# A change to a kernel

A Trainium2 kernel in raw Bass. Each change is traced through the code before it is run; then its result is given, and at the end why.

## The inputs

From the reference program:

~~~python
D_MODEL = 1024
BATCH = 1
SEQ = 512
DEPTH = 2
GRID_W = 64
CTX_LEN = 256
ROPE_THETA = 10000.0
RMS_EPS = 1e-6
GLA_HEADS = 4
GLA_DK = 64
GLA_DV = 128
GLA_RANK = 16
GLA_TAU = 16.0
GLA_CHUNK = 64
SWA_HEADS = 8
SWA_KV_HEADS = 2
SWA_HD = 64
WINDOW = 128
SWA_BLOCK = WINDOW
MLA_HEADS = 8
MLA_Q_RANK = 512
MLA_KV_RANK = 256
MLA_NOPE = 128
MLA_ROPE = 64
MLA_V = 128
MLA_BLOCK = 128
MLA_SCALE = (MLA_NOPE + MLA_ROPE) ** -0.5
N_EXPERTS = 64
TOP_K = 8
N_GROUPS = 8
TOPK_GROUPS = 4
D_EXPERT = 256
D_SHARED = 256
ROUTED_SCALE = 2.5
MOE_BLOCK = 128
EVEN_SPLITS = (GLA_HEADS * GLA_DK, GLA_HEADS * GLA_DK, GLA_HEADS * GLA_DV, GLA_HEADS * GLA_DV, GLA_RANK, GLA_RANK, SWA_HEADS * SWA_HD, SWA_KV_HEADS * SWA_HD, SWA_KV_HEADS * SWA_HD)
EVEN_IN = sum(EVEN_SPLITS)
EVEN_OUT = GLA_HEADS * GLA_DV + SWA_HEADS * SWA_HD
ODD_SPLITS = (MLA_Q_RANK, MLA_KV_RANK, MLA_ROPE)
ODD_IN = sum(ODD_SPLITS)
ODD_OUT = MLA_HEADS * MLA_V
N_EVEN = (DEPTH + 1) // 2
N_ODD = DEPTH // 2
~~~

The reference program's inputs, by name, type and shape:

~~~text
x: float32 [1, 512, 1024]
c: float32 [1, 1024]
ctx: float32 [1, 256, 1024]
c_ctx: float32 [1024]
w_mod: float32 [2, 1024, 6144]
b_mod: float32 [2, 6144]
g_mix_pre: float32 [2, 1024]
g_mix_post: float32 [2, 1024]
g_ffn_pre: float32 [2, 1024]
g_ffn_post: float32 [2, 1024]
w_in_e: float32 [1, 1024, 2336]
gla_wa2: float32 [1, 2, 16, 256]
gla_ba: float32 [1, 2, 256]
gla_norm: float32 [1, 128]
swa_sink: float32 [1, 8]
w_out_e: float32 [1, 1024, 1024]
w_in_o: float32 [1, 1024, 832]
mla_q_norm: float32 [1, 512]
mla_kv_norm: float32 [1, 256]
w_uq: float32 [1, 512, 1536]
w_ukv: float32 [1, 256, 2048]
w_out_o: float32 [1, 1024, 1024]
w_router: float32 [2, 1024, 64]
b_router: float32 [2, 64]
w_exp_gate: float32 [2, 64, 1024, 256]
w_exp_up: float32 [2, 64, 1024, 256]
w_exp_down: float32 [2, 64, 256, 1024]
w_sh_gate: float32 [2, 1024, 256]
w_sh_up: float32 [2, 1024, 256]
w_sh_down: float32 [2, 256, 1024]
~~~

## The kernel

This version passes the check below. Parts that the changes do not touch are left out, as marked.

~~~python
from contextlib import ExitStack
import numpy as np
import concourse.bass as bass
from concourse import mybir
F32 = mybir.dt.float32
I32 = mybir.dt.int32
ALU = mybir.AluOpType
ACT = mybir.ActivationFunctionType
AX = mybir.AxisListType.X
P = 128
D = 1024
KD = D // P
NCTX, NLAT = 256, 512
# ... lines 14 to 47 left out
class Phase:
# ... lines 49 to 60 left out
    def ps(self, name, shape, dt=F32):
        return self.stack.enter_context(self.nc.psum_tensor(self.tag + name, shape, dt))
# ... lines 63 to 88 left out
def start(tr):
    nc, dr = tr.nc, tr.dram
    halves, top = (slice(0, KD // 2), slice(KD // 2, KD)), (slice(0, 2), slice(SUB, SUB + 2))
    with Phase(nc) as ph:
# ... lines 93 to 95 left out
        rows = ph.sb("rows", [P, 2, 512])
        acc = [[ph.ps(f"acc{i}{b}", [P, 512]) for b in range(2)] for i in range(2)]
        turned = ph.ps("turned", [P, 2, KD, 2])
# ... lines 99 to 104 left out
        with ph.block() as block:
# ... lines 106 to 133 left out
            def _(pe):
                pe.wait_ge(silu_done, 1)
                def turn_rows(i):
                    pe.wait_ge(rows_done, 2 * i + 2)
                    for b in range(2):
                        for k in range(KD):
                            mm = nc.tensor.matmul(turned[b * SUB:(b + 1) * SUB, i, k, :], rows[top[b], i, k:512:KD],
# ... lines 141 to 154 left out
            def _(dve):
                nc.vector.memset(tr.eps[:], EPS).then_inc(filled, 1)
                nc.vector.memset(tr.ones[:], 1.0)
                nc.vector.memset(tr.slot_row[:, :, MAXBLK:MAXBLK + 8], QUADS * T)
                nc.vector.memset(tr.blocks[:], 0)
                for i in range(2):
                    dve.wait_ge(mod_done, i + 1)
                    for b in range(2):
                        nc.vector.tensor_copy(rows[top[b], i, :], acc[i][b][top[b], :]).then_inc(rows_done, 1)
# ... lines 164 to 168 left out
def pre_columns(dve, tr, layer, m, bcol, gcol, biased, raw=None):
# ... lines 170 to 178 left out
class ModulationEnd:
    def __init__(self, tr, ph):
        self.tr, self.nc = tr, tr.nc
# ... lines 182 to 184 left out
        self.rows = [ph.sb(f"mod_rows{i}", [P, 4, 2, KD]) for i in range(DEPTH)]
# ... lines 186 to 188 left out
    def sync(self, sp):
# ... lines 190 to 192 left out
        for layer in range(DEPTH):
            for s in range(2 - layer):
                sp.wait_ge(self.rows_done, 4 * (n // 4 + 1))
                for i in range(4):
                    sp.dma_start(self.tr.mod_row[layer, i, s, :].rearrange("(p k) -> p k", k=KD),
                                 self.rows[layer][:, i, s, :]).then_inc(self.stored, 16)
                    n += 1
        sp.wait_ge(self.stored, 16 * n)
    def vector(self, dve):
        n = 0
        for layer in range(DEPTH):
            at = 2 * layer
# ... lines 205 to 208 left out
            for s in range(2 - layer):
                self.nc.vector.tensor_tensor(mv[:, s, at:at + 4], mv[:, s, at:at + 4], bv[:, at:at + 4, :], ALU.add) \
# ... lines 211 to 213 left out
                gate_a, shift_f, scale_f, gate_f = (mv[:, s, at + i, :] for i in range(4))
                r = self.rows[layer]
                self.nc.vector.tensor_tensor(r[:, 0, s, :], gate_a, gv[:, 1, :], ALU.mult).then_inc(self.rows_done, 1)
                self.nc.vector.scalar_tensor_tensor(r[:, 1, s, :], scale_f, 1.0, gv[:, 2, :], ALU.add, ALU.mult) \
                    .then_inc(self.rows_done, 1)
                self.nc.vector.tensor_copy(r[:, 2, s, :], shift_f).then_inc(self.rows_done, 1)
                self.nc.vector.tensor_tensor(r[:, 3, s, :], gate_f, gv[:, 3, :], ALU.mult).then_inc(self.rows_done, 1)
def norm_transpose(tr, layer, uT, load_ahead):
    nc = tr.nc
    with Phase(nc) as ph:
        xn = [ph.sb(f"xn{i}", [P, D]) for i in range(2)]
        pt = [ph.ps(f"pt{i}", [P, 4, P]) for i in range(4)]
        scaled, turned, placed = ph.sem("scaled"), ph.sem("turned"), ph.sem("placed")
        placed_v = ph.sem("placed_v")
        with ph.block() as block:
            @block.sync
            def _(sp):
                load_ahead(sp)
            @block.scalar
            def _(act):
                for t in range(NT):
                    s = 1 if t < CT else 0
                    act.wait_ge(turned, 2 * t + 2)
                    for k in range(4, 8):
                        nc.scalar.activation(uT[:, k, t * P:(t + 1) * P], pt[(2 * t + 1) % 4][:, k - 4, :],
                                             ACT.Identity, bias=tr.pre_shift[:, layer, k, s:s + 1],
                                             scale=tr.pre_scale[:, layer, k, s:s + 1]).then_inc(placed, 1)
            @block.vector
            def _(dve):
                def scale(t):
                    if t >= 2:
                        dve.wait_ge(turned, 2 * (t - 1))
                    nc.vector.tensor_scalar(xn[t % 2][:], tr.h[:, t, :], tr.h_rs[:, t:t + 1], None, ALU.mult) \
                        .then_inc(scaled, 1)
                scale(0)
                for t in range(NT):
                    if t + 1 < NT:
                        scale(t + 1)
                    s = 1 if t < CT else 0
                    dve.wait_ge(turned, 2 * t + 1)
                    for k in range(4):
                        nc.vector.tensor_scalar(uT[:, k, t * P:(t + 1) * P], pt[(2 * t) % 4][:, k, :],
                                                tr.pre_scale[:, layer, k, s:s + 1], tr.pre_shift[:, layer, k, s:s + 1],
                                                ALU.mult, ALU.add).then_inc(placed_v, 1)
            @block.tensor
            def _(pe):
                for t in range(NT):
                    pe.wait_ge(scaled, t + 1)
                    for half in range(2):
                        if t >= 2:
                            pe.wait_ge(placed if half else placed_v, 4 * (t - 1))
                        for k in range(4):
                            mm = nc.tensor.transpose(pt[(2 * t + half) % 4][:, k, :],
                                                     xn[t % 2][:, half * 4 + k:D:KD], tr.ident[:])
                        mm.then_inc(turned, 1)
class Drains:
    def __init__(self, engines):
        self.engines = engines
    def count(self, n, engine):
        return sum(e == engine for e in self.engines[:n])
EVEN_GROUPS = [(Q0, V0), (SQ0, SK0), (SK0, EVEN_IN), (V0, G0), (G0, A0)]
def load_group(eng, tr, w, w_loaded, g):
    w_dram = tr.dram["w_in_e"][0].rearrange("(p k) n -> p k n", k=KD)
    a, b = EVEN_GROUPS[g]
    if g == 2:
        eng.dma_start(w[0][:, :, 0:b - a], w_dram[:, :, a:b]).then_inc(w_loaded[0], 16)
        eng.dma_start(w[0][:, :, b - a:b - a + 2 * GRANK], w_dram[:, :, A0:SQ0]).then_inc(w_loaded[0], 16)
    else:
        eng.dma_start(w[g % 2][:, :, 0:b - a], w_dram[:, :, a:b]).then_inc(w_loaded[g % 2], 16)
def even_project(tr, uT, qkT, aT, sqT, skT, v, gs, sv, spare, decays, w, w_loaded):
    nc, dr = tr.nc, tr.dram
    HALF = T // 2
    GROUPS = EVEN_GROUPS
    jobs = []
    jobs += [(0, "qk", i, hf) for i in range(4) for hf in range(2)]
    jobs += [(1, "sq", i, hf) for i in range(4) for hf in range(2)]
    jobs += [(2, "sk", 0, hf) for hf in range(2)]
    jobs += [(2, "sv", 0, t) for t in range(NT)]
    jobs += [(3, "v", 0, t) for t in range(NT)]
    jobs += [(3, "a", 0, hf) for hf in range(2)]
# ... lines 294 to 300 stand in the diff
    last_item = [max(m for m, (i, _) in enumerate(items) if i == j) + 1 for j in range(len(slices))]
    slots = len(jobs) - 3
    in_slot = [[m for m in range(len(items)) if m // 2 * slots // (len(items) // 2) == n] for n in range(len(jobs))]
    ROWS = 8
    loads = [1, 1, 3, 2, 4]
    last_of = [max(n for n, j in enumerate(jobs) if j[0] == g) + 1 for g in range(len(GROUPS))]
    with Phase(nc) as ph:
        ph.adopt(w_loaded)
        bank = [ph.ps(f"bank{i}", [P, 512]) for i in range(NB)]
        product, read_dve, read_act = ph.sem("product"), ph.sem("read_dve"), ph.sem("read_act")
        wm = [decays[:, i * KD * MC:(i + 1) * KD * MC].rearrange("p (k n) -> p k n", n=MC) for i in range(MBUF - 2)]
# ... lines 312 to 318 stand in the diff
        copied, stored = ph.sem("mod_copied"), [ph.sem(f"mod_stored{i}") for i in range(ROWS)]
        def target(kind, i, x):
            cols = slice(x * HALF, (x + 1) * HALF)
            if kind == "qk":
                return qkT[:, i, cols], P, HALF
            if kind == "a":
                return aT[:, cols], 2 * GRANK, HALF
            if kind == "sq":
                return sqT[:, i, cols], P, HALF
            if kind == "sk":
                return None, P, HALF
            if kind == "sv":
                return sv[:, x, :], P, SKV * SHD + 2 * GRANK
            return (v if kind == "v" else gs)[:, x, :], P, GH * GDV
        with ph.block() as block:
            @block.sync
            def _(sp):
                for m, (i, s) in enumerate(items):
                    layer, n = slices[i]
                    sp.wait_ge(copied, m + 1)
                    sp.dma_start(tr.mod_raw[layer, s:s + 1, n * MC:(n + 1) * MC],
                                 rows[m % 2 * SUB:m % 2 * SUB + 1, m // 2 % ROWS, :]).then_inc(stored[m // 2 % ROWS], 16)
                for q in range(ROWS):
                    sp.wait_ge(stored[q], 16 * sum(m // 2 % ROWS == q for m in range(len(items))))
            @block.gpsimd
            def _(pool):
                for i, (layer, n) in enumerate(slices):
                    if i >= MBUF:
                        pool.wait_ge(part_done, last_item[i - MBUF])
                    pool.dma_start(wm[i % MBUF], dr["w_mod"][layer].rearrange("(p k) n -> p k n", k=KD)
                                   [:, :, n * MC:(n + 1) * MC]).then_inc(wm_loaded[i % MBUF], 16)
            @block.tensor
            def _(pe):
                for n, (g, kind, i, x) in enumerate(jobs):
                    wt = w[g % 2]
                    if n == 0 or jobs[n - 1][0] != g:
                        pe.wait_ge(w_loaded[g % 2], 16 * loads[g])
                    if n >= NB:
                        e = engines[n - NB]
                        pe.wait_ge(read_dve if e == "dve" else read_act, drains.count(n - NB + 1, e))
                    _, m, cnt = target(kind, i, x)
                    o = bank[n % NB][0:m, 0:cnt]
                    if kind == "a":
                        pe.wait_ge(read_act, last_of[2])
                        for t in range(NT // 2):
                            mm = nc.tensor.transpose(o[:, t * P:(t + 1) * P], sv[:, x * (NT // 2) + t, SKV * SHD:], tr.ident[:])
                    for k in range(KD) if kind != "a" else ():
                        if kind in ("qk", "sq", "sk"):
                            rhs = uT[:, k, x * HALF:(x + 1) * HALF]
                            lhs = wt[:, k, i * P:(i + 1) * P]
                        else:
                            lhs = uT[:, k, x * P:(x + 1) * P]
                            rhs = wt[:, k, P:P + cnt] if kind == "sv" else wt[:, k, 0:cnt]
                        mm = nc.tensor.matmul(o, lhs, rhs, start=(k == 0), stop=(k == KD - 1))
                    mm.then_inc(product, 1)
                    for m in in_slot[n - 1] if n else []:
                        pe.wait_ge(part_done, in_slot[n - 1][-1] + 1)
# ... lines 376 to 382 stand in the diff
                for n, (g, kind, i, x) in enumerate(jobs):
                    pair = in_slot[n]
                    for m in pair:
                        sl = items[m][0]
                        dve.wait_ge(wm_loaded[sl % MBUF], 16 * (sl // MBUF + 1))
                        if m >= ABUF:
                            dve.wait_ge(reduced, m - ABUF + 1)
                    for two, k in [(pair[i:i + 2], k) for i in range(0, len(pair), 2) for k in range(KD)]:
                        for m in two:
                            sl, s = items[m]
                            acc, c = part[m % ABUF][:], tr.silu_c[:, k, s:s + 1]
                            if k == 0:
                                ins = nc.vector.tensor_scalar(acc, wm[sl % MBUF][:, k, :], c, None, ALU.mult)
                            else:
                                dve.wait_ge(term, m // 2 * 2 * (KD - 1) + 2 * (k - 1) + m % 2 + 1)
                                ins = nc.vector.scalar_tensor_tensor(acc, wm[sl % MBUF][:, k, :], c, acc,
                                                                     ALU.mult, ALU.add)
                            ins.then_inc(term if k < KD - 1 else part_done, 1)
                    if engines[n] == "dve":
                        dst, m, cnt = target(kind, i, x)
                        dve.wait_ge(product, n + 1)
                        nc.vector.tensor_copy(dst, bank[n % NB][0:m, 0:cnt]).then_inc(read_dve, 1)
            @block.scalar
            def _(act):
                for n, (g, kind, i, x) in enumerate(jobs):
                    for later in range(2, len(GROUPS)):
                        if n == last_of[later - 2]:
                            act.wait_ge(product, n)
                            load_group(act, tr, w, w_loaded, later)
                    if engines[n] == "act":
                        dst, m, cnt = target(kind, i, x)
                        act.wait_ge(product, n + 1)
                        if kind == "sk":
                            cols = slice(x * HALF, (x + 1) * HALF)
                            nc.scalar.copy(skT[0:SHD, 0, cols], bank[n % NB][0:SHD, 0:cnt])
                            nc.scalar.copy(skT[SHD:P, 1, cols], bank[n % NB][SHD:P, 0:cnt]).then_inc(read_act, 1)
                            act.wait_ge(read_act, n + 1)
                            act.dma_start(skT[SHD:P, 0, cols], skT[0:SHD, 0, cols]).then_inc(doubled, 16)
                            act.dma_start(skT[0:SHD, 1, cols], skT[SHD:P, 1, cols]).then_inc(doubled, 16)
                            dst = None
                        if dst is not None:
                            nc.scalar.activation(dst, bank[n % NB][0:m, 0:cnt], ACT.Silu if kind == "g" else ACT.Copy) \
                                .then_inc(read_act, 1)
                    for m in in_slot[n - 1] if n else []:
                        act.wait_ge(reduced, m + 1)
# ... lines 428 to 434 stand in the diff
def gla_states(tr, spare, qa, qb, kb, v, carry, sm, load_ahead):
    nc = tr.nc
    with Phase(nc) as ph:
        kbt = spare.rearrange("p (c x i) -> p c x i", c=NT, x=4)
        t, states = ph.sb("t", [P, 2, 2, GDV]), ph.sb("states", [P, 2, 2, 2, GDV])
        chunks = (0, 5, 1, 4, 2, 3)
        turn = [ph.ps(f"turn{i}", [P, 4, P]) for i in range(2)]
        gain = [ph.ps(f"gain{i}", [P, 4, GDV]) for i in range(NT)]
        turned, placed, gained = ph.sem("keys_turned"), ph.sem("keys_placed"), ph.sem("gained")
        added, state, spread = ph.sem("gain_added"), ph.sem("state_done"), ph.sem("state_spread")
        with ph.block() as block:
            @block.sync
            def _(sp):
                load_ahead(sp)
            @block.gpsimd
            def _(pool):
                for i in range(2):
                    other = slice((1 - i) * GDK, (2 - i) * GDK)
                    nc.gpsimd.memset(qb[other, :, :, i, :], 0.0)
                    nc.gpsimd.memset(sm[other, :, :, i, :], 0.0)
            @block.tensor
            def _(pe):
                def turn_keys(n):
                    if n >= 2:
                        pe.wait_ge(placed, n - 1)
                    for x in range(4):
                        mm = nc.tensor.transpose(turn[n % 2][:, x, :], kb[:, x, chunks[n] * P:(chunks[n] + 1) * P], tr.ident[:])
                    mm.then_inc(turned, 1)
                turn_keys(0)
                for n, c in enumerate(chunks):
                    if n + 1 < NT:
                        turn_keys(n + 1)
                    pe.wait_ge(placed, n + 1)
                    for x in range(4):
                        for i in range(2):
                            head = 2 * (x % 2) + i
                            mm = nc.tensor.matmul(gain[c][i * GDK:(i + 1) * GDK, x, :],
                                                  kbt[:, c, x, i * GDK:(i + 1) * GDK],
                                                  v[:, c, head * GDV:(head + 1) * GDV], start=True, stop=True)
                    mm.then_inc(gained, 1)
            @block.scalar
            def _(act):
                for n, c in enumerate(chunks):
                    act.wait_ge(turned, n + 1)
                    nc.scalar.copy(kbt[:, c, :, :], turn[n % 2][:]).then_inc(placed, 1)
                for s in range(NT - 1):
                    for d in range(2):
                        act.wait_ge(state, 2 * s + d + 1)
                        for i in range(2):
                            r = slice(i * GDK, (i + 1) * GDK)
                            m = nc.scalar.copy(sm[r, ORDER[d][s + 1], 2 * d:2 * d + 2, i, :], states[r, s % 2, d])
                        m.then_inc(spread, 1)
            @block.vector
            def _(dve):
                for x in range(4):
                    for i in range(2):
                        r = slice(i * GDK, (i + 1) * GDK)
                        nc.vector.tensor_copy(qb[r, x, :, i, :], qa[r, x, :].rearrange("p (c i) -> p c i", i=P))
                for s in range(NT - 1):
                    for d in range(2):
                        a, b = ORDER[d][s], ORDER[d][s + 1]
                        n = 2 * s + d
                        dve.wait_ge(gained, chunks.index(a) + 1)
                        g = gain[a][:, 2 * d:2 * d + 2, :]
                        if s:
                            dve.wait_ge(state, n - 1)
                            nc.vector.tensor_tensor(t[:, d], states[:, (s - 1) % 2, d], g, ALU.add).then_inc(added, 1)
                            dve.wait_ge(added, n - 1)
                            g = t[:, d]
                        if s >= 2:
                            dve.wait_ge(spread, n - 3)
                        nc.vector.tensor_tensor(states[:, s % 2, d], g, carry[:, d, b, :].unsqueeze(2).to_broadcast([P, 2, GDV]),
                                                ALU.mult).then_inc(state, 1)
def gla_outputs(tr, spare, qa, qb, kb, v, sm, gs, cat):
    nc, dr = tr.nc, tr.dram
    with Phase(nc) as ph:
        st = [ph.sb(f"st{i}", [P, GH, P]) for i in range(2)]
        parts = spare[:, 0:4 * GH * P].rearrange("p (m h n) -> p m h n", m=4, n=P)
        part = [[parts[:, 2 * i + d] for d in range(2)] for i in range(2)]
        norm = ph.sb("norm", [P, GDV])
# ... lines 515 to 517 left out
        sc = [[ph.ps(f"sc{i}{d}", [P, GH, P]) for d in range(2)] for i in range(2)]
        op = [[ph.ps(f"o{i}{j}", [P, GH, GDV]) for j in range(2)] for i in range(2)]
# ... lines 520 to 525 left out
        with ph.block() as block:
# ... lines 527 to 567 left out
            def _(dve):
                dve.wait_ge(loaded, 32)
                def mask_scores(c):
                    for d in range(2):
                        dve.wait_ge(scored, 2 * c + d + 1)
                        nc.vector.tensor_tensor(part[c % 2][d], sc[c % 2][d][:],
# ... lines 574 to 578 left out
                    nc.vector.tensor_tensor(st[c % 2][:], part[c % 2][0], part[c % 2][1], ALU.add).then_inc(joined, 1)
# ... lines 580 to 604 left out
            def _(act):
# ... lines 606 to 615 left out
                for c in range(NT):
                    act.wait_ge(state_done, c + 1)
                    nc.scalar.copy(cat[:, c, 0:GH * GDV].rearrange("p (h e) -> p h e", h=GH), op[c % 2][0][:]) \
# ... lines 619 to 629 left out
def local_attention(tr, sqT, skT, sv, cat, qkT, aT, qa, kb, carry):
# ... lines 631 to 640 left out
    with Phase(nc) as ph:
# ... lines 642 to 648 left out
        raw = [ph.ps(f"raw{i}", [P, 1024]) for i in range(2)]
        turn = [ph.ps(f"turn{i}", [P, 4, P]) for i in range(2)]
        ot, op = ph.ps("ot", [P, SH // SKV, P]), ph.ps("op", [P, SH // SKV, SKV, SHD])
        oT = ph.sb("oT", [P, SH // SKV, P])
        wa = cat[0:2 * GRANK, 4, 0:2 * GH * GDK].rearrange("p (d n) -> p d n", d=2)
        rope, part = cat[:, 0:2, 0:NLAT], cat[:, 2:4, 0:NLAT]
# ... lines 655 to 682 left out
        with ph.block() as block:
# ... lines 684 to 788 left out
            def _(dve):
# ... lines 790 to 794 left out
                def turn_halves():
                    dve.wait_ge(rope_loaded, 32)
                    for n, x in enumerate(rotating):
# ... lines 798 to 800 left out
                        nc.vector.tensor_tensor(part[:, n % 2, :], swaps[n % 4], rope[:, 1, :], ALU.mult) \
# ... lines 802 to 805 left out
                def add_cosines(n):
# ... lines 807 to 809 left out
                    nc.vector.tensor_tensor(x, x, part[:, n % 2, :], ALU.add).then_inc(rotated, 1)
# ... lines 811 to 916 left out
            def _(act):
# ... lines 918 to 926 left out
                def place(t):
                    for n in range(before(t), before(t + 1)):
                        if n % 2 == 1:
# ... lines 930 to 933 left out
                            nc.scalar.copy(pT[:, b, 4 * q:4 * q + 4, :], turn[1][:]).then_inc(placed_a, 1)
                def log_decays():
# ... lines 936 to 938 left out
                    for x in range(4):
                        act.wait_ge(exped, x + 1)
                        nc.scalar.activation(qa[:, x, :], qa[:, x, :], ACT.Ln, bias=tr.ones[:, 0:1]).then_inc(logged, 1)
# ... lines 942 to 946 left out
                def place_o(t):
# ... lines 948 to 950 left out
                    nc.scalar.copy(oT[:], ot[:]).then_inc(o_placed, 1)
# ... lines 952 to 1010 left out
def mix_out(tr, layer, cat, vT, tiles, w, w_loaded):
# ... lines 1012 to 1014 left out
    with Phase(nc) as ph:
# ... lines 1016 to 1022 left out
        cb = [ph.ps(f"cb{i}", [P, 4, P]) for i in range(2)]
        yb = [ph.ps(f"yb{i}", [P, D]) for i in range(2)]
        vb = [ph.ps(f"vb{i}", [P, 4, P]) for i in range(2)]
# ... lines 1026 to 1031 left out
        with ph.block() as block:
# ... lines 1033 to 1078 left out
            def _(act):
                def place_cat(n):
# ... lines 1081 to 1083 left out
                    nc.scalar.copy(cT[n % 2][:, 4:8, :], cb[1][:]).then_inc(cat_a, 1)
# ... lines 1085 to 1091 left out
                def place_v(n):
                    act.wait_ge(v_turned, 2 * n + 2)
                    nc.scalar.copy(vT[:, tiles[n], 4:8, :], vb[1][:]).then_inc(v_a, 1)
# ... lines 1095 to 1159 left out
def route(tr, layer, vT, picks, tiles, ring, xg, s_hT, s_sg, gu_landed, down_landed):
    nc, dr = tr.nc, tr.dram
    n_t = len(tiles)
    with Phase(nc) as ph:
        wr = ring[:, 0, 2048:2048 + KD * NE].rearrange("p (k e) -> p k e", k=KD)
        bias = ph.sb("bias", [P, NE])
        before, name = ph.sb("before", [P, P]), ph.sb("name", [P, NT, TOPK])
# ... lines 1167 to 1189 left out
        both, rounds, shares, ends, starts, share_ends, one32 = \
            (ph.sb(x, C) for x in ("both", "rounds", "shares", "ends", "starts", "share_ends", "one32"))
# ... lines 1192 to 1213 left out
        by_e_bank = ph.ps("by_e", [P, 512])
        by_e = by_e_bank[:, 0:HALF * P].rearrange("p (n t) -> p n t", t=P)
        lg = ph.ps("lg", [P, 2, 512])
# ... lines 1217 to 1219 left out
        rank = ph.ps("rank", [P, n_t + 1, NE])
        named = ph.ps("named", [P, MAXBLK])
        tab = ph.ps("tab", [P, QUADS, MAXBLK])
        owner = ph.ps("owner", [1, 3, P])
        by_place = ph.ps("by_place", [P, 2, 2, NE])
# ... lines 1225 to 1233 left out
        with ph.block() as block:
# ... lines 1235 to 1251 left out
            def _(pe):
# ... lines 1253 to 1277 left out
                at = shared_part(0, (12, 8)[layer])
# ... lines 1279 to 1281 left out
                for m in range(n_t):
                    after = chosen[:, m:m + 1, :].to_broadcast([P, n_t - m, NE])
                    mm = nc.tensor.matmul(rank[:, m + 1:n_t + 1, :], tr.ones[:], after, start=False, stop=(m == n_t - 1))
                mm.then_inc(ranked, 1)
                at = shared_part(at, (2, 1)[layer])
                pe.wait_ge(placed, 1)
                nc.tensor.matmul(sorted_ps, tr.ones[:], places[:], start=True, stop=True).then_inc(sorted_done, 1)
                at = shared_part(at, (4, 2)[layer])
                pe.wait_ge(kinds_set, 1)
                nc.tensor.matmul(kinds_ps, tr.ones[:], kinds[:], start=True, stop=True).then_inc(kinds_done, 1)
# ... lines 1292 to 1296 left out
                else:
                    nc.tensor.matmul(owner[:].rearrange("o i n -> o (i n)")[:, 0:SETS * 9], tr.ones[:, 0:1],
                                     spread[:], start=True, stop=True).then_inc(owners_row, 1)
                at = shared_part(at, here * KD - (n_t - 1) - at)
                for n in range(n_t):
                    if n:
                        at = shared_part(at, 1)
# ... lines 1304 to 1315 left out
            def _(act):
# ... lines 1317 to 1322 left out
                for g in range(here):
# ... lines 1324 to 1329 left out
                    else:
                        nc.scalar.copy(s_up[m % 2][:, cols], s_gu[g % 3][:, cols]).then_inc(s_read, 1)
# ... lines 1332 to 1341 left out
            def _(dve):
# ... lines 1343 to 1547 left out
                for at, m, a in ((PAIRS_AT, STEPS / 2, 0.0), (ROUNDS_AT, 1.0, 0.0), (LAST_ROUND_AT, 1.0, -1.0),
                                 (LAST_AT, float(STEPS), -1.0), (LAST_BUT_ONE_AT, float(STEPS), -2.0),
                                 (STORED_AT, 8.0 * STEPS, -16.0), (FREED_AT, 8.0 * STEPS, -8.0 * STEPS - 16.0)):
                    nc.vector.tensor_scalar(tr.blocks[0:1, at:at + 1], half, m, a, ALU.mult, ALU.add)
# ... lines 1552 to 1570 left out
def experts(tr, layer, cat, ring, xg, picks, tiles, s_hT, s_sg, gu_landed, down_landed):
# ... lines 1572 to 1590 left out
    with Phase(nc) as ph:
# ... lines 1592 to 1598 left out
        gu = [ph.ps(f"gu{i}", [P, 512]) for i in range(2)]
        hb = ph.ps("hb", [P, 2, P])
        y4 = ph.ps("y4", [P, 4, 512])
# ... lines 1602 to 1604 left out
        copied, gathered = ph.sem("index_copied"), [ph.sem(f"gathered{i}") for i in range(2)]
# ... lines 1606 to 1629 left out
        def table(eng, at, low, high):
            return eng.value_load(tr.blocks[0:1, at:at + 1], min_val=low, max_val=high)
# ... lines 1632 to 1645 left out
        with ph.block() as block:
# ... lines 1647 to 1663 left out
            def _(pool):
                def gather(g, q, i, first):
# ... lines 1666 to 1668 left out
                    nc.gpsimd.tensor_copy(idx[q][:], tr.slot_row[:, :, bass.ds(g, 1)].rearrange("p q g -> p (q g)")) \
                        .then_inc(copied, 1)
                    pool.wait_ge(copied, g + 1)
                    pool.sem_inc(seen, 1)
                    for part in range(QUADS):
                        nc.gpsimd.indirect_dma_start(
                            out=xg[q][:, part * D // QUADS:(part + 1) * D // QUADS], out_offset=None,
                            in_=tr.rows_x[:, :].rearrange("t (a n) -> (t a) n", a=QUADS),
                            in_offset=bass.IndirectOffsetOnAxis(ap=idx[q][:, part:part + 1], axis=0),
# ... lines 1678 to 1841 left out
            def _(act):
# ... lines 1843 to 1845 left out
                def read_y(q, g, n16):
# ... lines 1847 to 1849 left out
                    nc.scalar.copy(ys[q][:, 512:D], yb[1]).then_inc(y_a, 1)
# ... lines 1851 to 1910 left out
                def place_y(n):
                    act.wait_ge(taken, by_pe.index(seq.index((n, for_pe[n][-1]))) + 1)
                    nc.scalar.copy(cat[:, tiles[n], :].rearrange("p (i n) -> p i n", i=2),
# ... lines 1914 to 2075 left out
def shared_product(nc, out, ring, vT, tiles, part, breadth, k):
    h, f, i = part
# ... lines 2078 to 2090 left out
def odd_project(tr, uT, cqT, ckvT, krT, w, w_loaded, load_ahead):
# ... lines 2092 to 2094 left out
    with Phase(nc) as ph:
# ... lines 2096 to 2100 left out
        qb = [ph.ps(f"qb{i}", [P, MQR]) for i in range(2)]
        kb = [ph.ps(f"kb{i}", [P, 512]) for i in range(2)]
        tq, tk = ph.ps("tq", [P, KQ, P]), ph.ps("tk", [P, KK, P])
        rb = [ph.ps(f"rb{i}", [P, 512]) for i in range(2)]
# ... lines 2105 to 2107 left out
        with ph.block() as block:
# ... lines 2109 to 2149 left out
            def _(act):
                for hf in range(2):
                    act.wait_ge(rope_done, hf + 1)
                    nc.scalar.copy(krT[:, hf * HALF:(hf + 1) * HALF], rb[hf][:, 0:HALF])
# ... lines 2154 to 2195 left out
def latent_up(tr, cqT, ckvT, qnT, qrT, knT, krT, v, wn, wr, q_loaded):
# ... lines 2197 to 2199 left out
    NB = 6
# ... lines 2201 to 2206 left out
    with Phase(nc) as ph:
        ph.adopt([q_loaded])
        wk = ph.sb("wk", [P, KK, MH, MN + MV])
        bank = [ph.ps(f"bank{i}", [P, 512]) for i in range(NB)]
        rope, swap, part = ph.sb("rope", [P, 2, NLAT]), ph.sb("swap", [P, P]), ph.sb("part", [P, 2, NLAT])
        swaps = [ph.ps(f"swaps{i}", [P, NLAT]) for i in range(2)]
# ... lines 2213 to 2224 left out
        with ph.block() as block:
# ... lines 2226 to 2238 left out
            def _(pe):
                def swap_halves(n):
                    if n == 0:
                        pe.wait_ge(rope_loaded, 32)
                    else:
                        at = jobs.index(("qr", n - 1, 0))
                        pe.wait_ge(read_dve if engines[at] == "dve" else read_act, drains.count(at + 1, engines[at]))
# ... lines 2246 to 2249 left out
                for n, (kind, i, x) in enumerate(jobs):
                    if kind == "kn" and jobs[n - 1][0] != "kn":
                        pe.wait_ge(kv_loaded, 16)
                    if n >= NB:
                        e = engines[n - NB]
                        pe.wait_ge(read_dve if e == "dve" else read_act, drains.count(n - NB + 1, e))
                    o = bank[n % NB][:, 0:target(kind, i, x)[1]]
# ... lines 2257 to 2272 left out
            def _(dve):
                def turn_halves(n):
                    dve.wait_ge(rope_loaded, 32)
                    dve.wait_ge(swapped, n + 1)
                    nc.vector.tensor_tensor(part[:, n % 2, :], swaps[n % 2][:], rope[:, 1, :], ALU.mult).then_inc(sines, 1)
                def add_cosines(n):
# ... lines 2279 to 2281 left out
                    nc.vector.tensor_tensor(x, x, part[:, n % 2, :], ALU.add).then_inc(rotated, 1)
                for n, job in enumerate(jobs):
# ... lines 2284 to 2287 left out
                    if engines[n] == "dve":
                        dst, cnt = target(*job)
                        dve.wait_ge(product, n + 1)
                        nc.vector.tensor_copy(dst, bank[n % NB][:, 0:cnt]).then_inc(read_dve, 1)
            @block.scalar
            def _(act):
                for n, job in enumerate(jobs):
                    if engines[n] == "act":
                        dst, cnt = target(*job)
                        act.wait_ge(product, n + 1)
                        nc.scalar.copy(dst, bank[n % NB][:, 0:cnt]).then_inc(read_act, 1)
def latent_attention(tr, qnT, qrT, knT, krT, v, cat, spare, load_ahead):
# ... lines 2300 to 2312 left out
    at = {x: n for n, x in enumerate(bundles)}
    parts = [[(0, b) for b in range(4)], [(1, b) for b in range(4)], [(i, b) for i in range(2) for b in range(4, NT)]]
    with Phase(nc) as ph:
# ... lines 2316 to 2320 left out
        raw = [ph.ps(f"raw{i}", [P, 1024]) for i in range(2)]
        turn = [ph.ps(f"turn{i}", [P, 4, P]) for i in range(2)]
        ot = [ph.ps(f"ot{i}", [P, QT, P]) for i in range(2)]
# ... lines 2324 to 2336 left out
        with ph.block() as block:
# ... lines 2338 to 2342 left out
            def _(pe):
# ... lines 2344 to 2359 left out
                def turn_probs(u, x):
                    n = at["probs", u, x]
# ... lines 2362 to 2367 left out
                def values(couple, piece):
                    i, bs = piece // 2, range(piece % 2 * 3, piece % 2 * 3 + 3)
                    h = couple * 2 + i
                    if piece == 0:
                        last = at["probs", couple * QT + QT - 1, 2]
# ... lines 2373 to 2382 left out
                def turn_back(couple, i):
                    n = at["back", couple, i]
# ... lines 2385 to 2411 left out
            def _(dve):
# ... lines 2413 to 2419 left out
                def place(u):
                    couple, qt = divmod(u, QT)
                    n = at["probs", u, 0]
# ... lines 2423 to 2426 left out
                def norm(couple, i):
                    h = couple * 2 + i
                    n = at["back", couple, i]
# ... lines 2430 to 2450 left out
            def _(act):
                def exp(u):
                    for i, (h, qt) in enumerate(heads(u)):
                        act.wait_ge(negated, 2 * u + i + 1)
                        if u >= 2:
                            act.wait_ge(turned, at["probs", u - 2, 2] + 1)
                        nc.scalar.activation(p[u % 2][i][:], raw[i][:, 0:T], ACT.Exp, bias=nm[:, h, qt:qt + 1], scale=MSCALE,
                                             accum_out=total[:, h, qt:qt + 1]).then_inc(probs, 1)
                def place(u):
                    couple, qt = divmod(u, QT)
                    cols = slice(qt * P, (qt + 1) * P)
                    n = at["probs", u, 1]
                    act.wait_ge(turned, n + 1)
                    nc.scalar.copy(room[couple][1][:, :, cols], turn[n % 2][:]).then_inc(placed_a, 1)
                    n = at["probs", u, 2]
                    act.wait_ge(turned, n + 1)
                    nc.scalar.copy(room[couple][2][:, :, cols], turn[n % 2][:, 0:2, :])
                    nc.scalar.copy(room[couple][3][:, :, cols], turn[n % 2][:, 2:4, :]).then_inc(placed_a, 1)
                def place_o(couple, i):
                    act.wait_ge(attended, 2 * couple + i + 1)
                    if couple:
                        act.wait_ge(turned, at["back", couple - 1, i] + 1)
                    nc.scalar.copy(oT[i][:], ot[i][:]).then_inc(o_placed, 1)
# ... lines 2474 to 2510 left out
def build(nc, dram, out):
    tr = Trunk(nc, dram, out)
    with ExitStack() as st:
# ... lines 2514 to 2516 left out
        tr.h = sb("h", [P, NT, D])
        tr.slot_pair = sb("slot_pair", [P, MAXBLK + 8], I32)
        tr.slot_row, tr.blocks = sb("slot_row", [P, QUADS, MAXBLK + 8], I32), sb("blocks", [1, TABLE], I32)
        tr.w8 = sb("w8", [P, NT, TOPK])
        tr.pre_scale, tr.pre_shift = sb("pre_scale", [P, DEPTH, KD, 2]), sb("pre_shift", [P, DEPTH, KD, 2])
        tr.silu_c = sb("silu_c", [P, KD, 2])
        tr.h_ss, tr.h_rs = sb("h_ss", [P, NT]), sb("h_rs", [P, NT])
        tr.ident, tr.ones, tr.eps = sb("ident", [P, P]), sb("ones", [P, P]), sb("eps", [P, 1])
        tr.mod_raw = nc.dram_tensor("mod_raw", [DEPTH, 2, 6 * D], F32)
        tr.mod_row = nc.dram_tensor("mod_row", [DEPTH, 4, 2, D], F32)
        tr.rows_x = nc.dram_tensor("rows_x", [T, D], F32)
        tr.rows_y = nc.dram_tensor("rows_y", [T * TOPK, D], F32)
# ... lines 2529 to 2594 left out
~~~

## The check

Each version is built for the chip and then run in the instruction-level simulator with its race detector on. The run must end, and the outputs must be finite and agree with the reference within bounds. A version can fail by a data race, a semaphore race, a deadlock, NaN or inf, wrong values, a read of memory that it has not written, or a refusal by the build. The simulator fills memory that was never written with NaN and refuses most reads of bytes that still belong to an earlier tile.

## Change 1, to the kernel above

~~~diff
--- before.py
+++ after.py
@@ -294,7 +294,7 @@
     jobs += [(4, "g", 0, t) for t in range(NT)]
     engines = ["act" for _ in jobs]
     drains = Drains(engines)
-    NB = 6
+    NB = 4
     MC, MBUF, ABUF = 256, 5, 6
     slices = [(0, n) for n in range(2 * D // MC, 6 * D // MC)] + [(1, n) for n in range(6 * D // MC)]
     items = [(i, s) for i, (layer, n) in enumerate(slices) for s in range(1 if layer and n >= 2 * D // MC else 2)]
@@ -312,7 +312,7 @@
         wm += [spare[:, 2 * i:2 * i + 2, :].rearrange("p t (k n) -> p (t k) n", n=MC) for i in range(2)]
         part = [ph.sb(f"part{i}", [P, MC]) for i in range(ABUF)]
         rows = spare[:, 4:6, :].rearrange("p t (a n) -> p (t a) n", n=MC)
-        sums = [ph.ps(f"sums{i}", [P, 512]) for i in range(2)]
+        sums = [ph.ps(f"sums{i}", [P, 512]) for i in range(4)]
         wm_loaded = [ph.sem(f"wm_loaded{i}") for i in range(MBUF)]
         term, part_done, reduced = ph.sem("term"), ph.sem("part_done"), ph.sem("reduced")
         doubled = ph.sem("keys_doubled")
@@ -376,7 +376,7 @@
                         if m >= 4:
                             pe.wait_ge(copied, m - 3)
                         at = m % 2 * SUB
-                        nc.tensor.matmul(sums[m // 2 % 2][at:at + 1, 0:MC], tr.ones[:, 0:1], part[m % ABUF][:],
+                        nc.tensor.matmul(sums[m % 4][at:at + 1, 0:MC], tr.ones[:, 0:1], part[m % ABUF][:],
                                          start=True, stop=True).then_inc(reduced, 1)
             @block.vector
             def _(dve):
@@ -428,7 +428,7 @@
                         q, at = m // 2 % ROWS, m % 2 * SUB
                         if m >= 2 * ROWS:
                             act.wait_ge(stored[q], 32 * (m // (2 * ROWS)))
-                        nc.scalar.copy(rows[at:at + 1, q, :], sums[m // 2 % 2][at:at + 1, 0:MC]).then_inc(copied, 1)
+                        nc.scalar.copy(rows[at:at + 1, q, :], sums[m % 4][at:at + 1, 0:MC]).then_inc(copied, 1)
                 act.wait_ge(doubled, 64)
 ORDER = [list(range(NT)), list(range(CT))[::-1] + list(range(CT, NT))[::-1]]
 MID = P // 2 - 1
~~~

### Trace

1. The diff in order.
 - `NB = 6` becomes `NB = 4`: this sets the number of `bank{i}` PSUM tensors, the index `bank[n % NB]`, and the PE wait `n - NB + 1`.
 - The `sums` list grows from 2 to 4 PSUM tensors of `[P, 512]`.
 - The PE reduction writes `sums[m % 4][at:at + 1, 0:MC]` instead of `sums[m // 2 % 2]`.
 - The ACT copy reads `sums[m % 4][at:at + 1, 0:MC]`. Semaphores `reduced`, `copied`, `read_act` and `product` keep their counts.

2. PSUM space. `[P, 512]` in F32 is 2048 bytes per partition, one bank. Before: 6 + 2 = 8. After: 4 + 4 = 8. The Trainium skill gives 8 banks of 2 KiB, so the phase fills PSUM exactly as it did. The names `sums0` to `sums3` are distinct. Space closes.

3. Job counts. `jobs` holds 8 + 8 + 2 + 6 + 6 + 2 + 6 = 38. With `slices` of 16 for layer 0 and 24 for layer 1, `items` is 32 + 16 + 16 = 64. `slots` is 35, so pair p = m // 2 sits in slot p*35 // 32: p=0 in 0, p=16 in 17, p=31 in 1085 // 32 = 33. Each slot holds at most one pair, and the last is reduced and copied at n = 34, inside the loop.

4. Is a product bank overwritten before ACT has drained it? All engines are "act", so `drains.count(n - NB + 1, e)` is n - 3.
 - n=4: bank 0, waits `read_act` >= 1, meaning job 0 drained.
 - n=20: bank 0, waits 17, meaning job 16 drained.
 - n=37: bank 1, waits 34, meaning job 33 drained.
 For "sk" two copies run but only the second increments, so the count remains one per job; ScalarE is a strict FIFO queue, so that increment also follows the first copy. The reader uses the same `bank[n % NB]`. `act.wait_ge(read_act, n + 1)` counts jobs, not banks, so it is unaffected. Matches.

5. The "a" jobs, n=30 and 31, use banks 2 and 3, wait 27 and 28 for the bank, and then `last_of[2]` = 24 for `sv`. The latter is already met. The output `[32, 384]` fits its bank.

6. Do `sums` write and read agree, and is each reuse guarded? PE and ACT both use m % 4 and row m % 2 * SUB.
 - m=0: bank 0, row 0; m=1: bank 1, row SUB; m=2: bank 2, row 0; m=3: bank 3, row SUB.
 - m=4: bank 0, after `pe.wait_ge(copied, 1)`, so item 0 has been copied.
 - m=33: bank 1, after `copied` >= 30, so item 29, the previous user, is out.
 - m=63: bank 3, after `copied` >= 60, so item 59 is out.
 The distance of four is exactly the wait. ACT waits `reduced` >= m + 1 before reading; the skill states that matmuls complete in program order, so this is a true completion.

7. Could a PE write hit a bank that ACT reads? The skill says a collision is per bank and 32-partition quadrant. Items in flight together, at most four, now occupy four different banks. The old layout had pairs share a bank at rows 0 and SUB; the new one removes even that. A `start=True` clears bits only in its own bank and quadrant, and each item is a single matmul, so no accumulation is disturbed.

8. Operand legality: an output of one partition at row 0 or SUB, 256 columns, within one bank; ones as `[P, 1]`, `part` as `[P, 256]`. Row parity follows m as before, since m % 4 and m % 2 agree, so `rows[at:at + 1, q, :]` and the SP store still match.

9. Can the shorter bank ring cycle? PE at job n needs ACT's drain of job n - 4. ACT reaches it after copies of `in_slot[n - 6]`, whose reductions PE issued in iteration n - 5. PE's reduction in iteration n needs pair p - 2, in slot at most n - 3; ACT copies that by iteration n - 2, which needs `product` n - 1, already issued. DVE waits on `reduced` m - 5, older still, so `part_done` follows.

10. Weight loads: ACT issues group 2 at n=8 after `product` 8, and PE needs it at job 16; group 3 at 16 for job 24; group 4 at 24 for job 32. At job 16 PE has passed products up to 16, so ACT can reach iteration 8. No cycle appears.

11. Weighing: the riskiest new access is the write of `bank[n % 4]`, closed by `read_act` >= n - 3; the `sums[m % 4]` reuse is closed by `copied` >= m - 3. No fault found, and the forecast is a pass with less slack between PE and ACT.

Verdict before the run: it passes the check (chance of passing: 96 in 100).

### Result

The version passed the check. It also gave the right result on a Trainium2 chip.

## Why change 1 passed

A near version failed with a data race:

~~~text
PsumBankConflict: PSUM bank conflict (core 0): PE WRITE(p3_sums0) and the earlier Activation READ(p3_sums0) both use PSUM bank 6, partitions 0-31, and nothing orders them: the earlier instruction is Activation instruction #38 and engine PE is only synchronized with Activation instructions through #35.
Prior Instruction I-2217 : ACT TensorCopy wait:S[p3_reduced]>=1 out=[dt.float32@cat_e_set+4096:[[6144, 1], [1, 256]]] in=[dt.float32@p3_sums0_set:[[512, 1], [1, 256]]]  update:S[p3_mod_copied]++1
[cut]
~~~

From that version to this one:

~~~diff
--- before.py
+++ after.py
@@ -295,5 +295,5 @@
     engines = ["act" for _ in jobs]
     drains = Drains(engines)
-    NB = 6
+    NB = 4
     MC, MBUF, ABUF = 256, 5, 6
     slices = [(0, n) for n in range(2 * D // MC, 6 * D // MC)] + [(1, n) for n in range(6 * D // MC)]
@@ -313,5 +313,5 @@
         part = [ph.sb(f"part{i}", [P, MC]) for i in range(ABUF)]
         rows = spare[:, 4:6, :].rearrange("p t (a n) -> p (t a) n", n=MC)
-        sums = [ph.ps(f"sums{i}", [P, 512]) for i in range(2)]
+        sums = [ph.ps(f"sums{i}", [P, 512]) for i in range(4)]
         wm_loaded = [ph.sem(f"wm_loaded{i}") for i in range(MBUF)]
         term, part_done, reduced = ph.sem("term"), ph.sem("part_done"), ph.sem("reduced")
@@ -377,5 +377,5 @@
                             pe.wait_ge(copied, m - 3)
                         at = m % 2 * SUB
-                        nc.tensor.matmul(sums[m % 2][at:at + 1, m // 2 % 2 * MC:(m // 2 % 2 + 1) * MC], tr.ones[:, 0:1], part[m % ABUF][:],
+                        nc.tensor.matmul(sums[m % 4][at:at + 1, 0:MC], tr.ones[:, 0:1], part[m % ABUF][:],
                                          start=True, stop=True).then_inc(reduced, 1)
             @block.vector
@@ -429,5 +429,5 @@
                         if m >= 2 * ROWS:
                             act.wait_ge(stored[q], 32 * (m // (2 * ROWS)))
-                        nc.scalar.copy(rows[at:at + 1, q, :], sums[m % 2][at:at + 1, m // 2 % 2 * MC:(m // 2 % 2 + 1) * MC]).then_inc(copied, 1)
+                        nc.scalar.copy(rows[at:at + 1, q, :], sums[m % 4][at:at + 1, 0:MC]).then_inc(copied, 1)
                 act.wait_ge(doubled, 64)
 ORDER = [list(range(NT)), list(range(CT))[::-1] + list(range(CT, NT))[::-1]]
~~~

The change could most easily have broken at the reuse of a `sums` bank by PE while ACT still reads it. Both sides index `sums[m % 4]`, and `pe.wait_ge(copied, m - 3)` for `m >= 4` means that item m - 4, the bank's previous user, has been copied out. Item 4 waits for 1, item 33 for 30, item 63 for 60. At most four items are open at once, and they lie in four banks.

The near version kept the same wait but wrote `sums[m % 2]`, with `m // 2 % 2` choosing the column half. Items 0 and 2 then share `sums0` and row 0, and item 2 has no `copied` wait. The message names a PE write and an ACT read of `p3_sums0`, partitions 0-31. The read waits for `reduced` >= 1, so it is item 0; the write is likely item 2. Different columns do not help: the PSUM skill page states that two engines collide per bank and 32-partition quadrant, whatever the address, and the message applies that rule.

Lowering `NB` to 4 pays for the two added banks: 4 + 4 is still 8. The product ring stays guarded because its wait uses the same constant, `drains.count(n - NB + 1, e)`, so job n waits until job n - 4 is drained.

The trace in hindsight. Step 6 decided it: the reuse distance of four in `sums[m % 4]` equals the distance in `copied >= m - 3`, and its cases recount to items 0, 29 and 59. Step 7 states the rule, bank and quadrant, that the near version broke. Steps 3 to 5 also recount: 38 jobs, 64 items, 35 slots, and bank waits of 1, 17, 34, 27 and 28. The pass agrees with steps 9 and 10, which found no cycle with the shorter ring. `SUB` is not printed, but no deciding step needs its value, since items open together no longer share a bank.

To carry over. When PSUM results are spread over banks by an index, check that the reuse distance per bank and 32-partition quadrant, not per column range, is no shorter than the distance the existing semaphore wait covers.
